# A change to a kernel

A Trainium2 kernel in Tile. Each change is traced through the code before it is run; then its result is given, and at the end why.

## The inputs

From the reference program:

~~~python
D_MODEL = 1024
BATCH = 1
SEQ = 1024
DEPTH = 1
PLE_DIM = 256
D_FF = 2816
EPS = 1e-6
GLA_HEADS = 4
GLA_DK = 128
GLA_DV = 256
GLA_LOWRANK = 16
GLA_TAU = 16.0
GLA_CHUNK = 64
DSA_HEADS = 8
DSA_LATENT = 128
IDX_HEADS = 8
IDX_DIM = 64
TOPK_MAX = 256
Q_BLOCK = 128
REL_BUCKETS = 32
REL_MAX_DIST = 128
IN_SIZES = (
    GLA_HEADS * GLA_DK,
    GLA_HEADS * GLA_DK,
    GLA_HEADS * GLA_DV,
    GLA_HEADS * GLA_DV,
    GLA_LOWRANK,
    DSA_HEADS * DSA_LATENT,
    DSA_LATENT,
    IDX_HEADS * IDX_DIM,
    IDX_DIM,
    IDX_HEADS,
    2 * D_MODEL,
)
D_IN = sum(IN_SIZES)
kernel_name = "gla_dsa_parallel_hybrid_macaron"
_drawn_inputs = setup_inputs
def setup_inputs(seed: int = 0) -> dict:
    key = jax.random.key(seed)
    ks = jax.random.split(key, 24)
    L, D, F = DEPTH, D_MODEL, D_FF
    def dense(k, shape, fan_in):
        return jax.random.normal(k, shape, jnp.float32) * (fan_in ** -0.5)
    def gain(k, shape):
        return 1.0 + 0.05 * jax.random.normal(k, shape, jnp.float32)
    return {
        "x": jax.random.normal(ks[0], (BATCH, SEQ, D), jnp.float32),
        "p": jax.random.normal(ks[1], (DEPTH, BATCH, SEQ, PLE_DIM), jnp.float32),
        "ffn1_norm": gain(ks[2], (L, D)),
        "ffn1_w_in": dense(ks[3], (L, D, 2 * F), D),
        "ffn1_w_out": dense(ks[4], (L, F, D), F),
        "mix_norm": gain(ks[5], (L, D)),
        "mix_w_in": dense(ks[6], (L, D, D_IN), D),
        "gla_alpha_w": dense(ks[7], (L, GLA_LOWRANK, GLA_HEADS * GLA_DK), GLA_LOWRANK),
        "gla_alpha_b": 0.1 * jax.random.normal(ks[8], (L, GLA_HEADS * GLA_DK), jnp.float32),
        "gla_out_norm": gain(ks[9], (L, GLA_HEADS * GLA_DV)),
        "gla_w_out": dense(ks[10], (L, GLA_HEADS * GLA_DV, D), GLA_HEADS * GLA_DV),
        "ckv_norm": gain(ks[11], (L, DSA_LATENT)),
        "dsa_w_out": dense(ks[12], (L, DSA_HEADS * DSA_LATENT, D), DSA_HEADS * DSA_LATENT),
        "rel_bias": 0.5 * jax.random.normal(ks[13], (REL_BUCKETS, DSA_HEADS), jnp.float32),
        "mix_w_out": dense(ks[14], (L, D, D), D),
        "ffn2_norm": gain(ks[15], (L, D)),
        "ffn2_w_in": dense(ks[16], (L, D, 2 * F), D),
        "ffn2_w_out": dense(ks[17], (L, F, D), F),
        "ple_norm": gain(ks[18], (L, D)),
        "ple_w_gate": dense(ks[19], (L, D, D), D),
        "ple_w_proj": dense(ks[20], (L, PLE_DIM, D), PLE_DIM),
        "final_norm": gain(ks[21], (D,)),
    }
def setup_inputs(seed=0):
    import zlib
    import numpy as np
    out = dict(_drawn_inputs(seed))
    spreads = {}
    factors = {'gla_alpha_b': 4.714,
     'gla_out_norm': 11.206,
     'ckv_norm': 8.0,
     'ffn2_norm': 3.299,
     'ple_norm': 55.328}
    for name, (base, spread) in spreads.items():
        noise = np.random.default_rng([zlib.crc32(name.encode()), seed]).standard_normal(out[name].shape)
        drawn = base * np.exp(spread * noise) if base else spread * noise
        out[name] = __import__('jax').numpy.asarray(drawn.astype(out[name].dtype))
    for name, factor in factors.items():
        out[name] = (out[name] * factor).astype(out[name].dtype)
    return out
~~~

## The kernel

This version passes the check below. Parts that the changes do not touch are left out, as marked.

~~~python
import collections
import math
from contextlib import ExitStack
import numpy as np
import concourse.bass as bass
import concourse.tile as tile
from concourse import mybir
F32 = mybir.dt.float32
FR = mybir.dt.float32r
U8 = mybir.dt.uint8
I32 = mybir.dt.int32
AF = mybir.ActivationFunctionType
# ... lines 13 to 17 left out
P = 128
T = 1024
KD = 8
NF = 22
KP = KD // 2
FP = NF // 2
WINDOWS = ((0, 4), (4, 8), (8, 11))
ORDER = (0, 1, 2, 3, 4, 5, 6, 7)
AHEAD = 4
# ... lines 27 to 29 left out
H = 4
# ... lines 31 to 35 left out
SIGNED = 6
# ... lines 37 to 40 left out
BANK = {1: 0, 6: 0, 7: 0, 4: 0, 5: 1, 3: 1, 2: 2}
G1, GM, G2, GP, GF, GO = (8 * i for i in range(6))
GAB, GCK, NG = 48, 52, 53
MISC, IQ, DKV, GQ, GK, GV, DQ, GR, GT = 0, 1, 5, 6, 10, 14, 22, 30, 38
def F(ap):
    return ap.bitcast(F32)
class Layer:
    def __init__(self, tc, a):
        self.tc, self.nc, self.a = tc, tc.nc, a
        self.pe = None
        self.te, self.ve, self.ac, self.pl = (_InOrder(tc, getattr(tc.nc, e)) for e in ("tensor", "vector", "scalar", "gpsimd"))
    def pool(self, name, bufs=1, side=None, space=None):
        kw = {}
        if space is not None:
            kw["space"] = space
        if space is not DRAM:
            kw["reuse_waits"] = "tile"
        if side is not None:
            kw["side"] = side
        cm = self.tc.tile_pool(name=name, bufs=bufs, **kw)
        return cm
    def unit(self, pool, tag, name, dtype=F32, bufs=None, shape=(P, T)):
        kw = {} if bufs is None else {"bufs": bufs}
        return pool.tile(list(shape), dtype, tag=tag, name=name, **kw)
    def banks(self, **tags):
        if self.pe is not None:
            self.pe.close()
        self.pe = ExitStack()
        self.pp = self.pe.enter_context(self.pool("ps" + "".join(tags), space=PSUM))
        self.tags = tags
        self.turn = {"d": 0, "s": 0}
    def psum(self, shape, dtype, tag=None, name=None):
        if tag in self.tags:
            return self.pp.tile(shape, dtype, tag=tag, name=name, bufs=self.tags[tag])
        more = {"d": "e", "s": "t"}[tag]
        own = {"d": 2, "s": 1}[tag]
        n = own + self.tags.get(more, 0)
        i = self.turn[tag]
        self.turn[tag] = (i + 1) % n
        if i < own:
            return self.pg.tile(shape, dtype, tag=tag, name=name, bufs=own)
        return self.pp.tile(shape, dtype, tag=more, name=name, bufs=self.tags[more])
    def raw(self, src, kt, small=None):
        if small is not None:
            raw = small.tile([P, kt * P], F32, tag="m", name="wr")
        else:
            raw = self.wp.tile([P, kt * P], F32, tag="wr", name="wr", bufs=4)
        self.nc.sync.dma_start(raw, src)
        return raw
    def weight(self, src, kt, small=None, ac=None, eng=None, raw=None):
        nc = self.nc
        if raw is None:
            raw = self.raw(src, kt, small)
        if small is not None:
            wh, wl = (small.tile([P, kt * P], FR, tag="m", name=n) for n in ("wh", "wl"))
        else:
            wh, wl = (self.wp.tile([P, kt * P], FR, tag="w", name=n, bufs=5) for n in ("wh", "wl"))
        (ac or nc.scalar).activation(wh, raw, AF.Copy)
        (eng or self.weng).tensor_tensor(wl, raw, F(wh), op=ALU.subtract)
        return wh, wl
    def dense(self, src, kt, xs, w=None, halves=(0, 1), te=None, mid=None, order=None):
        te = te or self.nc.tensor
        wh, wl = w or self.weight(src, kt)
        ps = {h: self.psum([P, 512], F32, tag="d", name="pd") for h in halves}
        for i, k in enumerate(order or range(kt)):
            self.column(te, ps, (wh, wl), k, xs[k], i == 0, i == kt - 1)
            if mid is not None and i == kt - 3:
                next(mid, None)
        return [(slice(h * 512, h * 512 + 512), ps[h]) for h in halves]
    def column(self, te, ps, w, k, x, first, last):
        (wh, wl), (xh, xl) = w, x
        ks = slice(k * P, (k + 1) * P)
        for ww, moving in ((wh, (xh, xl)), (wl, (xh,))):
            for h in ps:
                for v in moving:
                    te.matmul(ps[h], ww[:, ks], v[:, h * 512:h * 512 + 512],
                              start=first and ww is wh and v is xh, stop=last and ww is wl)
    def split(self, src, pool, tag, gain=None, ac=None, eng=None):
        ac, eng = ac or self.nc.scalar, eng or self.nc.vector
        xh = pool.tile([P, T], FR, tag=tag, name="xh")
        xl = pool.tile([P, T], FR, tag=tag, name="xl")
        if gain is None:
            ac.activation(xh, src, AF.Copy)
            eng.tensor_tensor(xl, src, F(xh), op=ALU.subtract)
        else:
            g = self.gains[:, gain:gain + 1]
            ac.activation(xh, src, AF.Copy, scale=g)
            eng.scalar_tensor_tensor(xl, src, g, F(xh), op0=ALU.mult, op1=ALU.subtract)
        return xh, xl
    def rfactor(self, ss, n, out, direct=True, c0=0, c1=8):
        for _ in self.rsteps(ss, n, out, self.nc.tensor, direct, c0, c1):
            pass
    def rsteps(self, ss, n, out, te, direct=True, c0=0, c1=8):
        nc = self.nc
        nb = c1 - c0
        r = self.rp.tile([P, 8], F32, tag="r8", name="r8", bufs=2)[:, :nb]
        for a in range(c0, c1, 4):
            pt = self.psum([P, 4, P], F32, tag="s", name="pstat")
            for c in range(4):
                te.transpose(pt[:, c, :], ss[:, (a + c) * P:(a + c + 1) * P], self.ident)
            nc.vector.tensor_reduce(r[:, a - c0:a - c0 + 4], pt, axis=AX.X, op=ALU.add)
        nc.vector.tensor_scalar(r, r, 1.0 / n, EPS, op0=ALU.mult, op1=ALU.add)
        nc.gpsimd.tensor_tensor(r, r, self.mhalf[:, :nb], op=ALU.pow)
        if direct:
            dg = ss[:, c0 * P:c1 * P]
            nc.vector.tensor_tensor(dg.rearrange("p (c t) -> p c t", c=nb),
                                    self.ident[:, None, :].broadcast_to([P, nb, P]),
                                    r[:, :, None].broadcast_to([P, nb, P]), op=ALU.mult)
            yield
            for a in range(0, nb * P, 512):
                ps = self.psum([P, 512], F32, tag="s", name="pr")
                te.matmul(ps, self.ones, dg[:, a:a + 512], start=True, stop=True)
                nc.scalar.activation(out[:, c0 * P + a:c0 * P + a + 512], ps, AF.Copy)
            return
        pt = self.psum([P, 512], F32, tag="s", name="pr")
        te.transpose(pt[:nb, :P], r, self.ident)
        rt = self.rp.tile([P, P], F32, tag="rt", name="rt", bufs=1)
        nc.vector.tensor_copy(rt[:nb, :], pt[:nb, :P])
        row = self.dr.tile([nb, P], F32, name="d_r")
        nc.sync.dma_start(row, rt[:nb, :])
        w = row[:, :]
        nc.sync.dma_start(out[:, c0 * P:c1 * P], bass.AP(w.tensor, w.offset, [[0, P], [1, nb * P]]))
    def products(self, a, w):
        jobs = [_Job(a[w + "i"][f], KP) for f in range(NF)]
# ... lines 165 to 178 stand in the diff
            self.loaded += 1
            for r, row in enumerate(((2, 1), (1, 1))):
                t = self.wp.tile([P, 1024], F32, tag="wr", name="wr", bufs=4)
                self.nc.sync.dma_start(t[:, :2 * j.n], j.src[r])
# ... lines 183 to 189 stand in the diff
        p, x, y, op = (
            (5, (2, 1), (2, 2), ALU.add), (6, 5, (1, 1), ALU.subtract),
            (3, (1, 2), 6, ALU.subtract), (7, (1, 1), (2, 1), ALU.subtract))[step]
# ... lines 193 to 199 stand in the diff
        self.ve.tensor_tensor(w[:, 1, :n], src, F(w[:, 0, :n]), op=ALU.subtract)
        return w
    def split7(self):
        job, q = self.next
        if job < len(self.jobs):
            j = self.jobs[job]
            self.ready.append(self.headrest(j.w[SEVEN[q]], j.n))
            self.next = (job, q + 1) if q < 6 else (job + 1, 0)
    def seven(self, job):
        j, ps = self.jobs[job], {}
        for q, p in enumerate(SEVEN):
            at = BANK[p]
            new = at not in ps
            if new:
                ps[at] = self.psum([P, 512], F32, tag="d", name="pd")
            w = self.ready.pop(0)
            for i in range(j.n // P):
                x = j.ops[p][i]
                for ww, half in ((0, 0), (0, 1), (1, 0)):
# ... lines 219 to 276 stand in the diff
        def source(p, j):
            t, h = {1: (hid[2 * j], lo), 2: (hid[2 * j + 1], lo), 3: (hid[2 * j + 1], hi), 5: (ts[2 * j], lo),
                    4: (ts[2 * j], hi), 6: (ts[2 * j + 1], lo), 7: (ts[2 * j + 1], hi)}[p]
            return t[:, h]
        def feed(wi):
# ... lines 282 to 293 stand in the diff
        def bring(n):
            for j in (2 * n, 2 * n + 1):
                H[j] = hp.tile([P, T], F32, tag="h", name="hr")
                nc.sync.dma_start(H[j], (keep or self.a["xT"])[j])
        us = {}
        def sums(f):
            b1, b2 = us.pop(f - 1), us.pop(f)
            ta, tb = (hp.tile([P, T], F32, tag="h", name="ts") for _ in range(2))
            self.later(f + 1, 2, lambda: (
                self.ve.tensor_tensor(ta[:, lo], b1[:, hi], b1[:, lo], op=ALU.subtract),
                self.pl.tensor_tensor(tb[:, hi], b2[:, hi], b1[:, hi], op=ALU.subtract)))
            self.later(f + 1, 4, lambda: self.ve.tensor_tensor(tb[:, lo], b2[:, hi], ta[:, lo], op=ALU.subtract))
            self.later(f + 1, 5, lambda: (
                self.pl.tensor_tensor(ta[:, hi], b2[:, lo], tb[:, lo], op=ALU.subtract),
                nc.sync.dma_start(ts[f - 1], ta), nc.sync.dma_start(ts[f], tb)))
        def hidden(f):
            g = pool.tile([P, T], F32, tag="t", name="g")
            u = us[f] = hp.tile([P, T], F32, tag="h", name="u")
            tt = self.ve.tensor_tensor
            def final(A):
                self.ve.scalar_tensor_tensor(u[:, lo], A, 0.5, g[:, lo], op0=ALU.mult, op1=ALU.mult)
                nc.sync.dma_start(hid[f], u)
                if f % 2:
                    sums(f)
            def done(p, ps):
                if p in (1, 5, 6):
                    t, h = {1: (g, lo), 5: (u, hi), 6: (g, hi)}[p]
                    self.ac.activation(t[:, h], ps, AF.Copy)
                elif p == 7:
                    tt(u[:, hi], u[:, hi], ps, op=ALU.add)
                    self.ac.activation(g[:, hi], g[:, hi], AF.Silu)
                    self.pl.tensor_tensor(g[:, hi], g[:, hi], R[:, hi], op=ALU.mult)
                elif p == 4:
                    self.ve.scalar_tensor_tensor(u[:, hi], u[:, hi], 0.5, g[:, hi], op0=ALU.mult, op1=ALU.mult)
                    self.ac.activation(g[:, lo], g[:, lo], AF.Silu)
                    self.pl.tensor_tensor(g[:, lo], g[:, lo], R[:, lo], op=ALU.mult)
                    self.later(f + 1, 1, lambda: final(ps))
                else:
                    h = lo if p == 2 else hi
                    tt(g[:, h], g[:, h], ps, op=ALU.add)
                    tt(g[:, h], g[:, h], R[:, h], op=ALU.mult)
            return done
        def added(n):
            def done(p, ps):
                i, h = {1: (0, lo), 5: (1, hi), 6: (0, hi), 3: (0, hi), 7: (1, hi), 2: (0, lo), 4: (1, lo)}[p]
# ... lines 339 to 408 stand in the diff
                    if q in (4, 6) and raws:
                        self.first.append(self.weight(None, KD, ac=self.ac, eng=self.ve, raw=raws.pop(0)))
# ... lines 411 to 439 stand in the diff
        cp = es.enter_context(self.pool("const"))
        self.rp = cp
        self.pg = es.enter_context(self.pool("psg", space=PSUM))
        self.dr = dr = es.enter_context(self.pool("dr", space=DRAM))
        self.weng = nc.vector
        d = {}
        for nm, n in (("h", 8), ("q", 4), ("k", 4), ("v", 8), ("sgr", 8), ("dq", 8), ("gate", 16),
                      ("og", 16), ("od", 16), ("hid", NF), ("h2", KD)):
            d[nm] = [dr.tile([P, T], F32, name=f"d_{nm}{i}") for i in range(n)]
        d["ts"] = [dr.tile([P, T], F32, name=f"d_ts{i}") for i in range(NF)]
        d["dkv"] = dr.tile([P, T], F32, name="d_dkv")
        d["bias"] = dr.tile([P, AH, 256], F32, name="d_bias")
        d["rel"] = dr.tile([AH, 384], F32, name="d_rel")
        self.banks(e=5)
        ew = ExitStack()
        self.wp = ew.enter_context(self.pool("w1", side="right"))
        ex = ExitStack()
        xp = ex.enter_context(self.pool("x", bufs=16, side="right"))
        ef = ExitStack()
        hp = _Tagged(ef.enter_context(self.pool("h1")), {"h": 8})
        fp = self.wsp = _Tagged(ef.enter_context(self.pool("f1")), {"xb": 12, "t": 3, "m": 7, "ws": 3})
# ... lines 461 to 472 stand in the diff
        nc.vector.memset(self.ones, 1.0)
        self.mhalf = cp.tile([P, 16], F32, name="mhalf")
        nc.vector.memset(self.mhalf, -0.5)
        hs, xs, R, rs = self.ffn(hs, G1, GM, d, None, fp, hp, xp, (a["wm"][MISC], a["wm"][IQ]))
        for j in range(KD):
            nc.sync.dma_start(d["h"][j], hs[j])
        ef.close()
        self.banks(e=2, t=3)
        ek = ExitStack()
        mk = ek.enter_context(self.pool("mk"))
        em = ExitStack()
        mv = em.enter_context(self.pool("mv"))
        self.mixer_in(xs, (R, rs), d, mk, mv)
        self.banks(qk=3, pv=1, t=1)
        ea = ExitStack()
        at = ea.enter_context(self.pool("at"))
        gates = self.project([(GT + i, d["gate"][i], AF.Sigmoid) for i in range(16)], xs, R, mv)
        self.weave(self.latent(d, mk, at), gates, LAT_SHARE)
        ea.close()
        em.close()
        ex.close()
        ek.close()
        self.banks(e=5)
        self.weng = nc.vector
        ex = ExitStack()
        xp = ex.enter_context(self.pool("x2", bufs=16, side="right"))
        ey = ExitStack()
        yp = ey.enter_context(self.pool("y", bufs=16))
        hp = _Tagged(ey.enter_context(self.pool("h2")), {"h": 8})
        em = ExitStack()
        mg = _Tagged(em.enter_context(self.pool("mg")), {"t": 3})
        hs = self.mixer_out(d, mg, xp, yp, hp)
        em.close()
        ex.close()
# ... lines 507 to 513 stand in the diff
                pj = self.unit(fp, "t", "pj")
                nc.sync.dma_start(pj, a["pT"][j])
                pxs.append(self.split(pj, fp, "xb"))
        hs, xs, R, rs = self.ffn(hs, G2, GP, d, d["h2"], fp, hp, yp, (a["wpg"][0], a["wpg"][1]), embedding)
        ss = self.unit(fp, "xb", "ss")
        Rf = self.unit(fp, "xb", "Rf")
        for half in range(2):
            cs = slice(half * 512, half * 512 + 512)
            def gate(n):
                return self.dense(a["wpg"][n], KD, xs, halves=(half,))[0][1]
            def proj(n, te=None):
                return self.dense(None, 2, pxs, w=self.weight(a["wpp"][n], 2, fp), halves=(half,), te=te)[0][1]
            done = []
            if half == 0:
                ws = [self.first.pop(0) for _ in range(2)]
                pgs = [{0: self.psum([P, 512], F32, tag="d", name="pd")} for _ in ws]
                for i, k in enumerate(ORDER[:6]):
                    self.column(self.te, pgs[0], ws[0], k, xs[k], i == 0, False)
                pps = [proj(0, self.te)]
                for i, k in enumerate(ORDER[:6]):
                    self.column(self.te, pgs[1], ws[1], k, xs[k], i == 0, False)
                pps.append(proj(1, self.te))
                for n in range(2):
                    for k in ORDER[6:]:
                        self.column(self.te, pgs[n], ws[n], k, xs[k], False, k == ORDER[-1])
                next(rs)
                pps.append(proj(2, self.te))
                pgs.append({0: self.dense(a["wpg"][2], KD, xs, halves=(0,), te=self.te, mid=rs)[0][1]})
                done = [(pp, pg[0]) for pp, pg in zip(pps, pgs)]
            for n in range(KD):
                pg, pp = done.pop(0)[::-1] if done else (gate(n), proj(n))
                t = self.unit(fp, "t", "t1")
                g, y = t[:, :512], t[:, 512:]
                nc.vector.tensor_tensor(g, pg, R[:, cs], op=ALU.mult)
                nc.scalar.activation(g, g, AF.Sigmoid)
                nc.vector.tensor_tensor(y, pp, g, op=ALU.mult)
                h = hs[n][:, cs]
                nc.vector.tensor_tensor(h, h, y, op=ALU.add)
                if n == 0:
                    nc.scalar.activation(ss[:, cs], h, AF.Square)
                else:
                    nc.scalar.activation(g, h, AF.Square)
                    nc.vector.tensor_tensor(ss[:, cs], ss[:, cs], g, op=ALU.add)
            self.rfactor(ss, T, Rf, c0=4 * half, c1=4 * half + 4)
            for n in range(KD):
                h = hs[n][:, cs]
                nc.vector.scalar_tensor_tensor(h, h, self.gains[:, GF + n:GF + n + 1], Rf[:, cs],
# ... lines 561 to 567 left out
    def weave(self, first, second, share):
        c1 = c2 = 0.0
        while True:
            if c2 * share <= c1 * (1 - share):
                got = next(second, None)
                if got is not None:
# ... lines 574 to 576 left out
            got = next(first, None)
            if got is None:
                break
            c1 += got
        for _ in second:
            pass
    def mixer_in(self, xs, R, d, mk, mv):
        nc, a = self.nc, self.a
        wm = a["wm"]
        R, rs = R
# ... lines 587 to 594 left out
        def proj(i, **kw):
            return self.dense(wm[i], KD, xs, **kw)
        first = [proj(MISC, te=self.te, w=self.first.pop(0), order=ORDER)]
        next(rs)
        first.append(proj(IQ, te=self.te, w=self.first.pop(0), mid=rs))
        self.weng = nc.vector
        self.misc = misc = mi.tile([P, T], F32, name="misc")
        for hs, pm in first[0]:
            nc.vector.tensor_tensor(misc[:, hs], pm, R[:, hs], op=ALU.mult)
        zero = mv.tile([P, T], F32, tag="ev", name="zero", bufs=2)
# ... lines 605 to 608 left out
        klo = mx.tile([P, T], FR, tag="rl", name="klo", bufs=2)
        lo, hi = slice(0, 64), slice(64, 128)
        nc.scalar.activation(kst[lo], misc[lo], AF.Copy)
        nc.scalar.activation(kz0[lo], misc[lo], AF.Copy)
        nc.scalar.activation(kz0[hi], zero[hi], AF.Copy)
        nc.scalar.activation(kz1[lo], zero[lo], AF.Copy)
        nc.vector.tensor_tensor(klo[lo], misc[lo], F(kst[lo]), op=ALU.subtract)
        nc.sync.dma_start(F(kst[hi]), F(klo[lo]))
        nc.sync.dma_start(F(kz1[hi]), F(kz0[lo]))
# ... lines 618 to 620 left out
        def index_query(n):
            q = mv.tile([P, T], F32, tag="ev", name="iq", bufs=2)
            for hs, pq in proj(IQ + n) if n else first[1]:
                nc.vector.tensor_tensor(q[:, hs], pq, R[:, hs], op=ALU.mult)
            qh = [mx.tile([P, T], FR, tag="qh", name="qh", bufs=4) for _ in range(2)]
            ql = mx.tile([P, T], FR, tag="ql", name="ql", bufs=2)
            nc.scalar.activation(qh[0][lo], q[lo], AF.Copy)
            nc.scalar.activation(qh[1][hi], q[hi], AF.Copy)
            nc.vector.tensor_tensor(ql[lo], q[lo], F(qh[0][lo]), op=ALU.subtract)
            nc.vector.tensor_tensor(ql[hi], q[hi], F(qh[1][hi]), op=ALU.subtract)
            nc.sync.dma_start(F(qh[0][hi]), F(qh[0][lo]))
            nc.sync.dma_start(F(qh[1][lo]), F(qh[1][hi]))
            return qh, ql
        def index_score(n, qh, ql):
            for b in range(2, 8):
                nk = (b + 1) * P
                bs = slice(b * P, (b + 1) * P)
                for i in range(2):
# ... lines 639 to 642 left out
                    pss = [self.psum([P, 512], F32, tag="s", name="psc") for _ in cols]
                    for (c0, c1), ps in zip(cols, pss):
                        nc.tensor.matmul(ps[:, :c1 - c0], qh[i][:, bs], kst[:, c0:c1], start=True, stop=False)
                    for (c0, c1), ps in zip(cols, pss):
                        nc.tensor.matmul(ps[:, :c1 - c0], ql[:, bs], (kz0, kz1)[i][:, c0:c1], start=False, stop=True)
                    r = mx.tile([P, T], F32, tag="rl", name="relu", bufs=2)
                    for (c0, c1), ps in zip(cols, pss):
                        nc.scalar.activation(r[:, c0:c1], ps[:, :c1 - c0], AF.Relu)
# ... lines 651 to 653 left out
                    else:
                        nc.vector.scalar_tensor_tensor(sc[b], r[:, :nk], w, sc[b], op0=ALU.mult, op1=ALU.add)
        iq = [index_query(0)]
        for g in range(2):
            pt = self.psum([P, 4, P], F32, tag="s", name="ptr")
# ... lines 659 to 663 left out
        for n in range(1, 4):
            iq.append(index_query(n))
            index_score(n - 1, *iq[n - 1])
        dkv = mv.tile([P, T], F32, tag="ev", name="dkv", bufs=2)
        for hs, pk in proj(DKV):
            nc.vector.tensor_tensor(dkv[:, hs], pk, R[:, hs], op=ALU.mult)
# ... lines 670 to 674 left out
        for h in range(H):
# ... lines 676 to 682 left out
        for t, _ in enumerate(self.project(todo, xs, R, mv)):
            while spent < TOPK_PACE * (t + 1):
                got = next(rounds, None)
                if got is None:
# ... lines 687 to 691 left out
        for _ in rounds:
            pass
        eg.close()
    def topk(self, sc, cm, mv):
# ... lines 696 to 711 left out
        ve = _InOrder(self.tc, nc.vector)
        def count(bit, signed):
            blocks = by_sign if signed else range(2, SIGNED)
# ... lines 715 to 746 left out
        lo, up = small("lo", I32), small("up", I32)
        nc.vector.tensor_scalar(lo, key, 0xffff, None, op0=ALU.bitwise_and)
        nc.vector.tensor_scalar(up, key, 16, None, op0=ALU.logical_shift_right)
        nc.vector.tensor_scalar(lo, lo, 1, None, op0=ALU.add)
        nc.vector.tensor_scalar(cand, lo, 16, None, op0=ALU.logical_shift_right)
        nc.vector.tensor_tensor(up, up, cand, op=ALU.add)
        nc.vector.tensor_scalar(lo, lo, 0xffff, None, op0=ALU.bitwise_and)
        nc.vector.tensor_scalar(up, up, 16, None, op0=ALU.logical_shift_left)
        nc.vector.tensor_tensor(cand, lo, up, op=ALU.bitwise_or)
# ... lines 756 to 796 left out
    def gla(self, d, gp):
# ... lines 798 to 805 left out
        BUFS = {"e": 3, "X": 2, "o": 2}
# ... lines 807 to 811 left out
        for h in range(H):
# ... lines 813 to 895 left out
            sq = [u("ss"), u("e")]
            os = []
# ... lines 898 to 930 left out
    def latent(self, d, mk, at):
        nc, a = self.nc, self.a
        BUFS = {"l": 5, "pt": 4, "q": 4, "ct": 2}
        def u(tag, shape=(P, T), dtype=F32):
            return at.tile(list(shape), dtype, tag=tag, name=f"a_{tag}", bufs=BUFS.get(tag, 1))
# ... lines 936 to 961 left out
        ss = u("l")
# ... lines 963 to 978 left out
        for pair in range(AH // 2):
# ... lines 980 to 986 left out
            for b in range(8):
# ... lines 988 to 991 left out
                for i in range(2):
# ... lines 993 to 1008 left out
                    parts = []
# ... lines 1010 to 1031 left out
                for s0 in range(0, b + 1, 4):
                    s1 = min(s0 + 4, b + 1)
                    ph = u("pt", shape=(P, 4, 256), dtype=FR)
                    pl = u("pt", shape=(P, 4, 256), dtype=FR)
                    for s in range(s0, s1, 2):
# ... lines 1037 to 1041 left out
                        src = pt[:, :e].rearrange("p a b c -> p a (b c)")
                        xs = slice(s - s0, s - s0 + e)
# ... lines 1044 to 1059 left out
    def reload(self, src, pool):
        nc = self.nc
        xs = []
# ... lines 1063 to 1069 left out
    def mixer_out(self, d, mg, xp, yp, hp):
        nc, a = self.nc, self.a
        xs, ys, hs = [], [], []
# ... lines 1073 to 1096 left out
class _InOrder:
    def __init__(self, tc, eng):
        self.tc, self.eng, self.last = tc, eng, None
    def __getattr__(self, name):
        def call(*args, **kw):
            ins = getattr(self.eng, name)(*args, **kw)
            if self.last is not None:
                self.tc.add_manual_dep(ins.ins, self.last, NOSYNC, reason="program order")
# ... lines 1105 to 1109 left out
        self.src, self.n, self.blk = src, kps * P, {}
# ... lines 1111 to 1113 left out
    def tile(self, shape, dtype, tag=None, name=None, bufs=None):
        return self.p.tile(shape, dtype, tag=tag, name=name, bufs=bufs or self.b.get(tag, 1))
# ... lines 1116 to 1151 left out
        for wi, (k0, k1) in enumerate(WINDOWS):
# ... lines 1153 to 1165 left out
    for nm, src in (("wgo", "gla_w_out"), ("wdo", "dsa_w_out"), ("wmo", "mix_w_out"), ("wpg", "ple_w_gate"),
                    ("wpp", "ple_w_proj")):
# ... lines 1168 to 1187 left out
~~~

## The check

Each version is built for the chip and then run in the instruction-level simulator with its race detector on. The run must end, and the outputs must be finite and agree with the reference within bounds. A version can fail by a data race, a semaphore race, a deadlock, NaN or inf, wrong values, a read of memory that it has not written, or a refusal by the build. The simulator fills memory that was never written with NaN and refuses most reads of bytes that still belong to an earlier tile. Tile gives a tile its slot at its first write; tiles of one tag take their slots in the order in which the code first writes them, while other ready work may be reordered; a deadlock over slots is found when the kernel is built. The race detector takes semaphore waits and drains, with what follows from them, as order. Queue order serves between TensorE's matmuls and transposes, except in the row-tile case below; on another engine it does not order a compute instruction's write after an earlier compute instruction's read, whatever the distance. It also counts as data races, when nothing orders them, two engines on one PSUM bank and 32-partition quadrant, reads included; two matmuls from different row tiles of one tiling mode into one bank and quadrant; and two Pool instructions in which different Q7 cores both read or both write the same 16 partitions, the cores being counted from each operand's start partition. A wait on an engine's compute instruction covers its earlier compute instructions. Most reads of SBUF or PSUM bytes last written under another tensor's name are refused, padding included.

## Change 1, to the kernel above

~~~diff
--- before.py
+++ after.py
@@ -165,14 +165,17 @@
         for wi, (k0, k1) in enumerate(WINDOWS):
             jobs += [_Job(a[f"{w}o{wi}"][n], k1 - k0) for n in range(KP)]
         return jobs
-    def start(self, jobs):
-        self.jobs = jobs
+    def start(self, jobs, plain):
+        self.jobs, self.plain = jobs, plain
         self.loaded, self.ready, self.todo = 0, [], collections.defaultdict(list)
-        self.next = (1, 0)
+        self.next = (plain, 0)
         self.load7()
-        self.load7()
-        j = jobs[0]
-        j.w = {k: self.headrest(j.blk[k], j.n) for k in ((1, 1), (1, 2), (2, 1), (2, 2))}
+        self.blocks(0, (1, 2))
+    def blocks(self, f, rows):
+        j = self.jobs[f]
+        for r in rows:
+            for c in (1, 2):
+                j.w[r, c] = self.headrest(j.blk[r, c], j.n)
     def load7(self):
         if self.loaded < len(self.jobs):
             j = self.jobs[self.loaded]
@@ -183,7 +186,7 @@
                 for c in range(2):
                     j.blk[row[0], c + 1] = t[:, c * j.n:(c + 1) * j.n]
             j.w = {1: j.blk[1, 1], 2: j.blk[1, 2], 4: j.blk[2, 2], 7: j.blk[2, 1]}
-    def sums7(self, job, step):
+    def sums7(self, job, step, eng=None):
         if job >= len(self.jobs):
             return
         j = self.jobs[job]
@@ -193,7 +196,7 @@
         x, y = (j.blk[v] if isinstance(v, tuple) else j.w[v] for v in (x, y))
         if p != 7:
             j.w[p] = self.wsp.tile([P, 512], F32, tag="ws", name="ws")[:, :j.n]
-        self.pl.tensor_tensor(j.w[p], x, y, op=op)
+        (eng or self.pl).tensor_tensor(j.w[p], x, y, op=op)
     def headrest(self, src, n):
         w = self.wp.tile([P, 2, 512], FR, tag="w", name="w", bufs=5)
         self.ac.activation(w[:, 0, :n], src, AF.Copy)
@@ -219,58 +222,99 @@
                     self.te.matmul(ps[at], w[:, ww, i * P:(i + 1) * P], x[:, half * 512:half * 512 + 512],
                                    start=new and i == 0 and ww == 0 and half == 0,
                                    stop=(i + 1) * P == j.n and ww == 1, skip_group_check=True)
+            j.done(p, ps[at])
             self.split7()
             if q < 4:
-                self.sums7(job + 1, q)
+                self.sums7(job + 1, q, self.ve if job in self.crowded else None)
             if q == 3:
                 self.load7()
-            j.done(p, ps[at])
             for f in self.todo.pop((job, q), []):
                 f()
             yield q
     def later(self, job, q, f):
         self.todo[job + q // 7, q % 7].append(f)
-    def part(self, src, pool, tag, ac=None, eng=None):
+    def head(self, src, pool, tag, gain=None):
         o = pool.tile([P, T], FR, tag=tag, name="xo")
-        (ac or self.ac).activation(o[:, :512], src, AF.Copy)
-        (eng or self.ve).tensor_tensor(o[:, 512:], src, F(o[:, :512]), op=ALU.subtract)
+        if gain is None:
+            self.ac.activation(o[:, :512], src, AF.Copy)
+        else:
+            self.ac.activation(o[:, :512], src, AF.Copy, scale=gain)
+        return o
+    def rest(self, o, src, gain=None):
+        if gain is None:
+            self.ve.tensor_tensor(o[:, 512:], src, F(o[:, :512]), op=ALU.subtract)
+        else:
+            self.ve.scalar_tensor_tensor(o[:, 512:], src, gain, F(o[:, :512]), op0=ALU.mult, op1=ALU.subtract)
+    def part(self, src, pool, tag):
+        o = self.head(src, pool, tag)
+        self.rest(o, src)
         return o
     def ffn(self, hs, gain, gain2, d, keep, pool, hp, xa, follow, beside=None):
         nc = self.nc
+        plain = self.plain
         lo, hi = slice(0, 512), slice(512, 1024)
-        vx, ax, px = nc.vector, nc.scalar, nc.gpsimd
+        self.crowded = (NF - 1, NF)
         def place(p):
             return (xa, "x") if p < 5 else (pool, "xb")
         def m(name="m"):
             return pool.tile([P, 512], F32, tag="m", name=name)
         xs = {p: [None] * KP for p in SEVEN}
-        plain, late = {}, []
-        square, R, rs = self.squares(pool, False)
-        def ready(kp):
-            y1, y2 = hs[2 * kp], hs[2 * kp + 1]
-            t1, t2, t3 = m(), m(), m()
-            vx.tensor_tensor(t1, y1[:, hi], y1[:, lo], op=ALU.subtract)
-            px.tensor_tensor(t3, y2[:, hi], y1[:, hi], op=ALU.subtract)
-            vx.tensor_tensor(t2, y2[:, hi], t1, op=ALU.subtract)
-            px.tensor_tensor(y2[:, lo], y2[:, lo], t2, op=ALU.subtract)
-            for p, t in ((5, t1), (6, t2), (7, t3)):
-                xs[p][kp] = self.part(t, *place(p), ax, vx)
-            def four():
-                xs[4][kp] = self.part(y2[:, lo], *place(4))
-            self.later(1, kp, four)
-        for kp in range(KP):
-            for j in (2 * kp, 2 * kp + 1):
+        alone = {}
+        square, R, rs = self.squares(pool)
+        gains = [self.gains[:, gain + j:gain + j + 1] for j in range(KD)]
+        def tile_alone(j):
+            if keep is not None:
+                nc.sync.dma_start(keep[j], hs[j])
+            two = ((1, lo), (0, hi)) if j % 2 == 0 else ((2, lo), (3, hi))
+            os = [self.head(hs[j][:, h], *place(p), gains[j]) for p, h in two]
+            for (p, h), o in zip(two, os):
+                self.rest(o, hs[j][:, h], gains[j])
+                alone[j, h.start] = o
+                if p:
+                    xs[p][j // 2] = o
+        def with_sums(p, kps=range(KP)):
+            at = {}
+            for kp in kps:
+                y1, y2 = hs[2 * kp], hs[2 * kp + 1]
+                g1, g2 = gains[2 * kp:2 * kp + 2]
+                if p == 5:
+                    o, x = y1[:, lo], None
+                    self.ve.tensor_tensor(o, y1[:, hi], y1[:, lo], op=ALU.subtract)
+                    self.ac.activation(o, o, AF.Copy, scale=g1)
+                elif p == 6:
+                    o, x, y = y1[:, lo], y2[:, hi], y1[:, lo]
+                elif p == 7:
+                    o, x, y = y1[:, hi], y2[:, hi], y1[:, hi]
+                    self.ac.activation(o, o, AF.Copy, scale=g1)
+                else:
+                    o, x, y = y2[:, lo], y2[:, lo], y1[:, lo]
+                if x is not None:
+                    self.ve.scalar_tensor_tensor(o, x, g2, y, op0=ALU.mult, op1=ALU.subtract)
+                at[kp] = o
+                xs[p][kp] = self.head(o, *place(p))
+            for kp in kps:
+                self.rest(xs[p][kp], at[kp])
+        for j in range(KD):
+            tile_alone(j)
+            if plain == 1:
                 square(j, hs[j])
-                if keep is not None:
-                    nc.sync.dma_start(keep[j], hs[j])
-                vx.tensor_scalar(hs[j], hs[j], self.gains[:, gain + j:gain + j + 1], None, op0=ALU.mult)
-                for p, h in (((1, lo), (0, hi)), ((2, lo), (3, hi)))[j % 2]:
-                    o = plain[j, h.start] = self.part(hs[j][:, h], *place(p), ax, vx)
-                    if p:
-                        xs[p][kp] = o
-            if kp:
-                ready(kp - 1)
-        ready(KP - 1)
+        if plain > 1:
+            for j in range(KD):
+                square(j, hs[j])
+            self.blocks(1, (1,))
+            self.load7()
+        else:
+            self.load7()
+            self.sums7(plain, 0, self.ve)
+            self.split7()
+        with_sums(5)
+        if plain > 1:
+            self.blocks(1, (2,))
+            self.load7()
+        else:
+            self.sums7(plain, 1, self.ve)
+            self.sums7(plain, 2, self.ve)
+            self.split7()
         ops = [{p: [None] * (k1 - k0) for p in SEVEN} for k0, k1 in WINDOWS]
         H = [None] * KD
         hid, ts = d["hid"], d["ts"]
@@ -282,12 +326,16 @@
             k0, k1 = WINDOWS[wi]
             todo = [(p, i) for p in SEVEN for i in range(k1 - k0)]
             n, asked = len(todo), []
-            for c in range(n):
+            def ask():
                 while todo and len(asked) < 6:
                     p, i = todo.pop(0)
                     t = m("b")
                     nc.sync.dma_start(t, source(p, k0 + i))
                     asked.append((t, p, i))
+            ask()
+            yield 0
+            for c in range(n):
+                ask()
                 t, p, i = asked.pop(0)
                 ops[wi][p][i] = self.part(t, *place(p))
                 yield c + 1
@@ -339,70 +387,106 @@
                 t = H[2 * n + i][:, h]
                 self.ve.tensor_tensor(t, t, ps, op=ALU.add)
             return done
-        for f in range(1, NF):
+        for f in range(plain, NF):
             self.jobs[f].ops = xs
         for wi in range(len(WINDOWS)):
             for n in range(KP):
                 j = self.jobs[NF + wi * KP + n]
                 j.ops, j.done = ops[wi], added(n)
-        w = self.jobs[0].w
-        pp = {(a, h): self.psum([P, 512], F32, tag="d", name="pd") for a in range(2) for h in (0, 512)}
-        for step in range(4):
-            self.sums7(1, step)
-        self.load7()
-        self.split7()
-        for kp in range(KP):
+        pps = []
+        def matmuls(f, kp, i, a, h, first, last):
+            w, x, ps = self.jobs[f].w[a + 1, i + 1], alone[2 * kp + i, h], pps[f][a, h]
             ks = slice(kp * P, (kp + 1) * P)
-            for i in range(2):
-                for a in range(2):
-                    for ww, halves in ((0, (0, 512)), (1, (0,))):
-                        for h in (0, 512):
-                            for v in halves:
-                                self.te.matmul(pp[a, h], w[a + 1, i + 1][:, ww, ks], plain[2 * kp + i, h][:, v:v + 512],
-                                               start=(kp == 0 and i == 0 and ww == 0 and v == 0),
-                                               stop=(kp == KP - 1 and i == 1 and ww == 1))
-        for _ in range(AHEAD - 1):
-            self.split7()
-        next(rs)
-        self.later(1, 0, lambda: next(rs, None))
-        def first():
+            for ww, v in ((0, 0), (0, 512), (1, 0)):
+                self.te.matmul(ps, w[:, ww, ks], x[:, v:v + 512], start=first and ww == 0 and v == 0,
+                               stop=last and ww == 1)
+        def evacuate(f):
             g = pool.tile([P, T], F32, tag="t", name="g")
-            u = us[0] = hp.tile([P, T], F32, tag="h", name="u")
+            u = us[f] = (pool.tile([P, T], F32, tag="t", name="u") if f + 1 < plain else
+                         hp.tile([P, T], F32, tag="h", name="u"))
             for a, t in enumerate((g, u)):
                 for h in (lo, hi):
-                    self.ve.tensor_tensor(t[:, h], pp[a, h.start], R[:, h], op=ALU.mult)
+                    self.ve.tensor_tensor(t[:, h], pps[f][a, h.start], R[:, h], op=ALU.mult)
             self.ac.activation(g, g, AF.Silu)
             self.ve.scalar_tensor_tensor(u, u, 0.5, g, op0=ALU.mult, op1=ALU.mult)
-            nc.sync.dma_start(hid[0], u)
-        self.later(1, 1, first)
+            nc.sync.dma_start(hid[f], u)
+            if f % 2:
+                sums(f)
+        pps.append({(a, h): self.psum([P, 512], F32, tag="d", name="pd") for a in range(2) for h in (0, 512)})
+        for kp in range(KP):
+            if kp == KP - 1 and plain == 1:
+                next(rs)
+            for a, i in ((a, i) for a in range(2) for i in range(2)) if kp == KP - 1 else \
+                    ((a, i) for i in range(2) for a in range(2)):
+                for h in (0, 512):
+                    matmuls(0, kp, i, a, h, kp == 0 and i == 0, kp == KP - 1 and i == 1)
+        if plain == 1:
+            next(rs, None)
+            with_sums(6)
+            self.sums7(plain, 3, self.ve)
+            self.split7()
+            with_sums(7)
+            self.split7()
+        else:
+            pps.append({})
+            for a, h in ((0, 0), (0, 512), (1, 0), (1, 512)):
+                if (a, h) == (1, 0):
+                    next(rs, None)
+                elif (a, h) == (0, 512):
+                    next(rs)
+                    with_sums(6)
+                elif (a, h) == (1, 512):
+                    evacuate(0)
+                pps[1][a, h] = self.psum([P, 512], F32, tag="d", name="pd")
+                for kp in range(KP):
+                    for i in range(2):
+                        matmuls(1, kp, i, a, h, kp == 0 and i == 0, kp == KP - 1 and i == 1)
+            self.sums7(plain, 0, self.ve)
+            self.split7()
+            self.sums7(plain, 1, self.ve)
+            self.sums7(plain, 2, self.ve)
+            self.split7()
+            self.split7()
+            with_sums(7)
+            self.sums7(plain, 3, self.ve)
+            self.split7()
+        for kp in range(KP):
+            self.later(plain, kp, lambda kp=kp: with_sums(4, (kp,)))
+        self.later(plain, 1, lambda: evacuate(plain - 1))
         feeds, made, turn = None, 0, 0
         follow, raws, xn = list(follow), [], None
-        for job in range(1, len(self.jobs)):
+        for job in range(plain, len(self.jobs)):
             if job < NF:
                 self.jobs[job].done = hidden(job)
             out = job - NF
             last = job == len(self.jobs) - 1
             if out + 1 in (0, KP, 2 * KP):
                 wi = (out + 1) // KP
-                feeds, made, turn = feed(wi), 0, 0
+                made, turn = 0, 0
                 total, freed = 7 * (WINDOWS[wi][1] - WINDOWS[wi][0]), self.jobs[job].n // P
             if out == 2 * KP:
-                square, Rn, rsn = self.squares(pool, True)
+                square, Rn, rsn = self.squares(pool)
                 xn = [None] * KD
             def take(*js):
                 for j in js:
                     xn[j] = self.split(H[j], xa, "x", gain2 + j, self.ac, self.ve)
             for q in self.seven(job):
-                if feeds is not None:
+                if feeds is not None and out + 1 not in (-1, KP - 1, 2 * KP - 1):
                     turn += 1
-                    while made < min(total, -(-total * turn // 12), freed * turn):
+                    while made < min(total, -(-total * turn // 13), freed * turn):
                         made = next(feeds)
                     if made == total:
                         feeds = None
-                if job == NF - 1 and q in (3, 6):
-                    bring(q // 3 - 1)
-                if job == NF and q > 4:
-                    bring(q - 3)
+                if out + 2 in (0, KP, 2 * KP) and q == 5:
+                    feeds = feed((out + 2) // KP)
+                    next(feeds)
+                if -1 <= out < KP - 1 and q == 4:
+                    bring(out + 1)
+                if out > 2 * KP and q in (2, 4):
+                    j = 2 * (out - 2 * KP - 1) + (q == 4)
+                    square(j, H[j])
+                    if j < 2:
+                        take(j)
                 if last:
                     if q < len(follow):
                         raws.append(self.raw(follow[q], KD))
@@ -411,29 +495,20 @@
                     take(*{0: (2,), 3: (3, 4), 5: (5,), 6: (6, 7)}.get(q, ()))
                     if q == 2 and beside is not None:
                         beside()
-            if out >= 2 * KP:
-                n = out - 2 * KP
-                for j in (2 * n, 2 * n + 1):
-                    square(j, H[j])
-                if n == 0:
-                    take(0, 1)
+        for j in (KD - 2, KD - 1):
+            square(j, H[j])
         return H, xn, Rn, rsn
-    def squares(self, tpool, ordered):
-        nc = self.nc
-        ve, ac, pl = (self.ve, self.ac, self.pl) if ordered else (nc.vector, nc.scalar, nc.gpsimd)
-        parts = [self.unit(self.rp, "ss", "ss", bufs=1), self.unit(tpool, "t", "ss")]
+    def squares(self, tpool):
+        ss = self.unit(self.rp, "ss", "ss", bufs=1)
         R = self.unit(self.rp, "R", "R", bufs=1)
         def square(j, h):
-            ss = parts[j % 2]
-            if j < 2:
-                ac.activation(ss, h, AF.Square)
+            if j == 0:
+                self.ac.activation(ss, h, AF.Square)
             else:
                 sq = self.unit(tpool, "t", "sq")
-                ac.activation(sq, h, AF.Square)
-                (ve if j > 5 else pl).tensor_tensor(ss, ss, sq, op=ALU.add)
-            if j == KD - 1:
-                ve.tensor_tensor(parts[0], parts[0], parts[1], op=ALU.add)
-        return square, R, self.rsteps(parts[0], T, R, self.te)
+                self.ac.activation(sq, h, AF.Square)
+                self.ve.tensor_tensor(ss, ss, sq, op=ALU.add)
+        return square, R, self.rsteps(ss, T, R, self.te)
     def run(self):
         tc, nc, a = self.tc, self.nc, self.a
         es = ExitStack()
@@ -461,12 +536,13 @@
         self.gains = cp.tile([P, NG], F32, name="gains")
         nc.sync.dma_start(self.gains, a["gains"])
         self.first = []
-        self.start(self.products(a, "w1"))
+        self.start(self.products(a, "w1"), 2)
         hs = []
         for j in range(KD):
             hj = self.unit(hp, "h", f"h{j}")
             nc.sync.dma_start(hj, a["xT"][j])
             hs.append(hj)
+        self.load7()
         self.ident = cp.tile([P, P], F32, name="ident")
         nc.sync.dma_start(self.ident, a["consts"][:, 0:128])
         self.ones = cp.tile([P, P], F32, name="ones")
@@ -507,7 +583,8 @@
         ef = ExitStack()
         fp = self.wsp = _Tagged(ef.enter_context(self.pool("f2")), {"xb": 12, "t": 3, "m": 7, "ws": 3})
         self.weng = nc.vector
-        self.start(self.products(a, "w2"))
+        self.start(self.products(a, "w2"), 1)
+        self.load7()
         pxs = []
         def embedding():
             for j in range(2):
~~~

### Trace

1. The diff, hunk by hunk.
   - `start(jobs, plain)`: `self.next = (plain, 0)`, one `load7`, and `blocks` fills `j.w[r, c]` (tag `w`, 5 slots).
   - `sums7` gains `eng`.
   - `seven`: `j.done` moves before `split7`; jobs in `crowded` form sums on VectorE.
   - `part` is split into `head` and `rest`, with an optional gain.
   - `ffn` prelude: the gain is folded into splits; `with_sums` works in place in `hs` (tag `h`, 8 slots). The `m` temporaries go.
   - `feed` yields 0 after its first asks (tag `m`, 7 slots).
   - Job 0, or jobs 0 and 1, run as plain products (`pps`, PSUM tags `d` and `e`). Pace 13 replaces 12; `bring`, `square` and `take` move.
   - `squares` uses one `ss`. `run` passes plain 2, then 1, with a `load7` after each `start`.

2. Do the in-place sums give the old operands? Old: t1 = y1hi − y1lo, t2 = y2hi − t1, t3 = y2hi − y1hi, fourth = y2lo − t2, all on gained values.
   - p=5: `y1[:, lo]` becomes the raw difference, then `scale=g1`: t1.
   - p=6: y2hi·g2 − y1lo = t2, into y1lo.
   - p=7: `self.ac.activation(o, o, AF.Copy, scale=g1)` gains y1hi, whose raw value p=5 has already used; then y2hi·g2 − y1hi = t3.
   - p=4: y2lo·g2 − y1lo, where y1lo still holds t2.

   The calls come as 5, 6, 7, 4 in both branches. `square` and `keep[j]` read `hs` raw: `tile_alone` and `square` stand before `with_sums(5)`. `rest` of each p reads `at[kp]` before the next p overwrites it. Values agree.

3. Operand legality. `activation(..., scale=g)` with a `[P,1]` gain and `scalar_tensor_tensor` with a pointer scalar are both forms `split` uses. All operands lie in SBUF from partition 0. In-place operands are the same elements, so a two-port mode meets no shifted overlap.

4. Plain products. `pps[f][a, h]` starts at kp=0, i=0, ww=0, v=0 and stops at kp=3, i=1, ww=1. At kp=3 the order is a then i, so i=1 is still last per bank. Each of the four accumulators is one 512-column bank, so no group clears another's bits; the Trainium skill's PSUM page says `first_mm` clears a whole bank per quadrant.

5. PSUM rotation with plain=2. Own 2 plus e=5 gives 7. `pps[0]` takes d, d, e, e; `pps[1]` takes e, e, e, then d. Does that last d wait for something issued after it? `evacuate(0)` is called on (1, 512) before `self.psum`, and `next(rs, None)` on (1, 0) finished R. Job 2 then takes the second d slot, also released by `evacuate(0)`, and two e slots released likewise. No cycle. Statistics use tag `s` only.

6. Slots of `w`, plain=2. Job 0 holds four, `blocks(1, (1,))` needs a fifth and sixth. The sixth waits for job 0's matmuls, which stand later in the code. Do they need anything behind the blocked ScalarE instruction? They read `alone` and job 0's `w`, all issued earlier, and fresh banks. No. Job 1's other two blocks get slots from job 0 as well. The split of job 2's first product takes the remaining slot, and the next three take those of job 1, whose matmuls all precede.

7. Slots of `w`, plain=1. Four blocks plus one split fill five; the second `split7` waits for job 0. On TensorE `next(rs)` stands before kp=3. Its transposes need `ss`, complete in `tile_alone`, and its reduces go through plain `nc.vector`, outside the ordered chain. The one `s` slot is freed by them. The matmuls can proceed, so this closes too.

8. Raw weights (`wr`, 4 slots, 2 per job). Plain=2: jobs 0 and 1 fill them, job 2 takes job 0's after `blocks(0)`, and job 3 takes job 1's after `blocks(1, (2,))`. Four splits precede job 2; at its q=3 eight have been made, so job 2's raws are consumed when job 4 is loaded. Plain=1: three loaded, job 3 at q=3. `sums7(job + 1)` always finds a loaded job.

9. `x` tiles: the alone tiles p=0..3 take all 16. The four p=4 tiles come from `later(plain, kp)`, after the last matmul on the p=0 tiles. `SEVEN` is left out, but the `added` table and the `take` schedule fit 1, 5, 6, 3, 7, 2, 4; p=4 at q=6 follows q=3. `xb`: 3·4 = 12.

10. `h` tiles in job 2. (2,0) frees hs0 and hs1. `hidden(2)` writes u at q=1, and `evacuate(1)` writes its u at (2,1), after hs2 and hs3. `ta` and `tb` are written at (2,2), after hs4 and hs5: four live, six freed. The `t` tag holds u0, the g of job 2 and the g of `evacuate(1)`: three slots, and u0 ends at (2,2), before job 3's g. This fits exactly.

11. `sums(1)` pops us[0] and us[1]; both exist, and its `later(2, 2)` is registered while (2,1) runs, so it is executed. For plain=1 `evacuate(0)` does not call it and `hidden(1)` does, at (2,1).

12. Feeds. Window 0 opens at job 20, q=5, with six tiles asked; job 20's q=6 is excluded. Turn 1: 3 parts; turn 7: ceil(196/13) = 16, four products ready before job 22. Turn 11 gives 24 ≥ 20 before q=4, turn 12 gives 26 ≥ 24, and turn 13 gives 28 before q=6. Window 2: 12, then 18 ≥ 15, 20 ≥ 18, 21. At most 6 asked plus one in use make 7 `m` tiles. Would a reset of `made` meet an old feed? Each is exhausted at turn 13, in the window's first job.

13. `bring(n)` stands at q=4 of the job before `added(n)`. At job 22, q=4: u20, u21, H0, H1, ta, tb, then H2 and H3 make 8. The first six never wait on H2, and (22,5) ends u20, u21, ta and tb before H4. It closes.

14. Tail. `square` covers j=0,1 in out=9, 2,3 in 10, 4,5 in 11, and 6,7 after the loop, each after its `added`. `take(0)` and `take(1)` use the four `x` slots beside window 2's twelve; the last job's takes are as before. The `ss` slot's old tile ended with the first `rs`.

15. `crowded` moves the sums of jobs 22 and 23 to VectorE. Tags and order of the `ws` tiles stay: a slot of p=5 is read by its split before the next job's step 0. The early `done` moves a PSUM read ahead of the splits.

16. Callers of `part`, `squares` or `start` with old arguments in left-out lines cannot be seen; the printed callers all match.

17. Weighing. No fault was found. The riskiest new access is the sixth `w` tile, written while job 0's matmuls are still ahead; it closes because those matmuls read only `alone`, job 0's blocks and fresh banks. Next comes the `h` tag, exactly full at job 22. The forecast is that the version builds, ends and agrees with the reference.

Verdict before the run: it passes the check (chance of passing: 83 in 100).

### Result

The version passed the check. It also gave the right result on a Trainium2 chip.

## Why change 1 passed

A near version deadlocked:

~~~text
DeadlockException: Deadlock detected!
Tile wr_760 (needed by I-761, InstDMACopy from kernel.py::185) is waiting for a slot of tag 'wr' (without tag= or offset=, a tile's tag is its name) of pool 'w1' (bufs=4); all of that tag's slots are held by wr_343, wr_345, wr_373, wr_375.
Tile u_591 (needed by I-594, InstTensorTensor from kernel.py::1179) is waiting for a slot of tag 'h' of pool 'h1' (bufs=8); all of that tag's slots are held by h0_239, h1_241, h2_243, h3_245, h4_247, h5_249, h6_251, h7_253.
If the tiles on a line above must be live at the same time, raise bufs= for their tag or give some of them another tag.
[cut]
~~~

From that version to this one:

~~~diff
--- before.py
+++ after.py
@@ -403,5 +403,6 @@
         def evacuate(f):
             g = pool.tile([P, T], F32, tag="t", name="g")
-            u = us[f] = hp.tile([P, T], F32, tag="h", name="u")
+            u = us[f] = (pool.tile([P, T], F32, tag="t", name="u") if f + 1 < plain else
+                         hp.tile([P, T], F32, tag="h", name="u"))
             for a, t in enumerate((g, u)):
                 for h in (lo, hi):
@@ -427,5 +428,4 @@
             with_sums(7)
             self.split7()
-            self.later(plain, 1, lambda: evacuate(0))
         else:
             pps.append({})
@@ -451,7 +451,7 @@
             self.sums7(plain, 3, self.ve)
             self.split7()
-            self.later(plain, 1, lambda: evacuate(1))
         for kp in range(KP):
-            self.later(plain, 1 + kp, lambda kp=kp: with_sums(4, (kp,)))
+            self.later(plain, kp, lambda kp=kp: with_sums(4, (kp,)))
+        self.later(plain, 1, lambda: evacuate(plain - 1))
         feeds, made, turn = None, 0, 0
         follow, raws, xn = list(follow), [], None
~~~

The weak point is tag `h`. Its 8 slots are filled by h0 to h7, which now also hold the in-place sums until `with_sums(4, ...)`, the last reader of each pair.

With `plain` 2, `evacuate(0)` is called inside the plain products, before `with_sums(7)` and every `with_sums(4, ...)`. In the near version its `u` came from `h`. The message shows this: `u_591` waits while `h0_239` to `h7_253` hold all slots. `self.ve` keeps program order, so the later VectorE sums that would free them wait behind that write. The `wr_760` line is likely a consequence: the stalled sums and splits keep the raw weights.

Here `u` takes tag `t` when `f + 1 < plain`. The second edit is likely needed too: `with_sums(4, (0,))` now runs at (2,0), before `hidden(2)` writes its `u`, and the call for pair 1 is registered before `evacuate(plain - 1)`. In the near version both `u` tiles would have come before any `h` tile was freed, likely a second cycle (not run separately). `t` has room: u0, the `g` of `evacuate(1)` and the `g` of job 2 make 3.

The rule, that a first write waits for a slot and a cycle of such waits is refused, is in the message; the order is in `_InOrder`.

The trace in hindsight. The forecast was right. Step 10 decided it: it counts `h` and `t` in job 2 correctly and puts u0 in `t`. It never asks what would happen if u0 needed an `h` slot while all eight were held, so the deciding line is used but not tested.

Step 7 is false in "complete in `tile_alone`": `ss` is completed by the `square(j, hs[j])` calls beside it. Step 17 ranks the sixth `w` tile as riskiest; the run of the near version shows the `u` of `evacuate(0)` was.

Step 9 inferred `SEVEN`, and step 16 could not see callers in left-out lines; the pass settles that the build and run accept both. The correct chip result is separate evidence for the values.

To carry over. When sums are moved in place into tiles that fill every slot of a tag, check each new tile of that tag for a first write that comes, in an engine's enforced order, before the last reads of the old ones.
